# A change to a kernel

A Trainium2 kernel in raw Bass. Each change is traced through the code before it is run; then its result is given, and at the end why.

## The inputs

From the reference program:

~~~python
D_MODEL = 1024
BATCH = 1
SEQ = 2048
DEPTH = 1
DEC_BATCH = 1
DEC_SEQ = 64
PAST_LEN = 2048
CHUNK = 64
WINDOW = 128
WIN_CHUNKS = WINDOW // CHUNK
SWA_ROWS = min(WINDOW, PAST_LEN)
HEAD_DIM = 64
N_HEADS_A = D_MODEL // HEAD_DIM
N_KV_A = N_HEADS_A // 4
Q_PER_KV = N_HEADS_A // N_KV_A
D_ATTN = N_HEADS_A * HEAD_DIM
D_KV = N_KV_A * HEAD_DIM
D_SSD = D_MODEL
SSD_HEAD_DIM = 64
N_HEADS_B = D_SSD // SSD_HEAD_DIM
N_GROUPS = 2
HEADS_PER_GROUP = N_HEADS_B // N_GROUPS
D_STATE = 128
CONV_W = 4
D_CONV = D_SSD + 2 * N_GROUPS * D_STATE
SSD_CHUNK = 64
N_BUCKETS = 32
MAX_DISTANCE = 128
EPS = 1e-6
NEG_INF = -1e30
SPLITS = (D_ATTN, D_KV, D_KV, D_ATTN, D_CONV, D_SSD, N_HEADS_B, D_MODEL, D_MODEL)
D_IN = 2 * D_ATTN + 2 * D_KV + D_CONV + D_SSD + N_HEADS_B + 2 * D_MODEL
kernel_name = 'hybrid_swa_sink_ssd_streaming_step'
_drawn_inputs = setup_inputs
def setup_inputs(seed: int = 0) -> dict:
    key = jax.random.key(seed)
    ks = jax.random.split(key, 24)
    def nrm(k, shape, s=1.0):
        return s * jax.random.normal(k, shape, jnp.float32)
    dt0 = jnp.exp(jax.random.uniform(ks[14], (DEPTH, N_HEADS_B), jnp.float32, math.log(1e-3), math.log(1e-1)))
    return {
        'x_prompt': nrm(ks[0], (BATCH, SEQ, D_MODEL)),
        'x_sample': nrm(ks[1], (DEC_BATCH, DEC_SEQ, D_MODEL)),
        'cache_k': nrm(ks[2], (DEPTH, DEC_BATCH, SWA_ROWS, N_KV_A, HEAD_DIM)),
        'cache_v': nrm(ks[3], (DEPTH, DEC_BATCH, SWA_ROWS, N_KV_A, HEAD_DIM)),
        'state_conv': nrm(ks[4], (DEPTH, DEC_BATCH, CONV_W - 1, D_CONV)),
        'state_ssm': nrm(ks[5], (DEPTH, DEC_BATCH, N_HEADS_B, SSD_HEAD_DIM, D_STATE), 0.3),
        'rel_table': nrm(ks[6], (N_BUCKETS, N_HEADS_A), 0.5),
        'norm_w': 1.0 + nrm(ks[7], (DEPTH, D_MODEL), 0.1),
        'w_in': nrm(ks[8], (DEPTH, D_MODEL, D_IN), D_MODEL ** -0.5),
        'q_norm_w': 1.0 + nrm(ks[9], (DEPTH, HEAD_DIM), 0.1),
        'k_norm_w': 1.0 + nrm(ks[10], (DEPTH, HEAD_DIM), 0.1),
        'sinks': nrm(ks[11], (DEPTH, N_HEADS_A), 0.5),
        'conv_w': nrm(ks[12], (DEPTH, CONV_W, D_CONV), CONV_W ** -0.5),
        'conv_b': nrm(ks[13], (DEPTH, D_CONV), 0.02),
        'dt_bias': dt0 + jnp.log(-jnp.expm1(-dt0)),
        'a_log': jnp.log(jax.random.uniform(ks[15], (DEPTH, N_HEADS_B), jnp.float32, 1.0, 16.0)),
        'd_skip': 1.0 + nrm(ks[16], (DEPTH, N_HEADS_B), 0.1),
        'ssd_norm_w': 1.0 + nrm(ks[17], (DEPTH, D_SSD), 0.1),
        'w_o_attn': nrm(ks[18], (DEPTH, D_ATTN, D_MODEL), D_ATTN ** -0.5),
        'w_o_ssd': nrm(ks[19], (DEPTH, D_SSD, D_MODEL), D_SSD ** -0.5),
        'w_out': nrm(ks[20], (DEPTH, D_MODEL, D_MODEL), D_MODEL ** -0.5),
    }
def setup_inputs(seed=0):
    import zlib
    import numpy as np
    out = dict(_drawn_inputs(seed))
    spreads = {}
    factors = {'rel_table': 2.927, 'q_norm_w': 8.0, 'sinks': 64.0}
    for name, (base, spread) in spreads.items():
        noise = np.random.default_rng([zlib.crc32(name.encode()), seed]).standard_normal(out[name].shape)
        drawn = base * np.exp(spread * noise) if base else spread * noise
        out[name] = __import__('jax').numpy.asarray(drawn.astype(out[name].dtype))
    for name, factor in factors.items():
        out[name] = (out[name] * factor).astype(out[name].dtype)
    return out
~~~

## The kernel

This version passes the check below. Parts that the changes do not touch are left out, as marked.

~~~python
from contextlib import ExitStack
import numpy as np
import concourse.bass as bass
from concourse import mybir
FP32 = mybir.dt.float32
F32R = mybir.dt.float32r
ALU = mybir.AluOpType
ACT = mybir.ActivationFunctionType
AX = mybir.AxisListType
P = 128
D = 1024
KT = D // P
# ... lines 13 to 15 left out
CHUNK = 64
HEAD = 64
NKV = 4
NH = 16
PAIRS = NH // 2
# ... lines 21 to 23 left out
UNITS = 5
BLOCK = 424
BANK = 512
# ... lines 27 to 33 left out
COL_G = COL_DT + NH
def block_cols(b):
    return b * BLOCK, min(BLOCK, TOK - b * BLOCK)
def pieces():
    cut = [(*block_cols(b), b) for b in range(UNITS - 1)]
    last = (UNITS - 1) * BLOCK
    return cut + [(last, SEQ - last, UNITS - 1), (SEQ, SAMPLE, UNITS - 1)]
def spread(ap, n):
    return ap.unsqueeze(2).to_broadcast([ap.shape[0], ap.shape[1], n])
def split_matmul(pe, out, hi, lo, whi, wlo, first, last):
    pe.matmul(out, hi, whi, start=first, stop=False)
    pe.matmul(out, hi, wlo, start=False, stop=False)
    return pe.matmul(out, lo, whi, start=False, stop=last)
def project_inputs(nc, io):
    ctx = ExitStack()
    with ctx:
# ... lines 50 to 53 left out
        def sem(name):
            io.first_semaphores.append(nc.alloc_semaphore(name=name))
            return io.first_semaphores[-1]
        PASSES, NB, XR = 3, 352, 88
        PW = 2 * NB
        XT = PW // XR
        NX = PASSES * XT
        PAIR_COUNT = 28
        PRODUCTS = 7
        ALL = PASSES * PAIR_COUNT
        NREL = io.bucket_onehot.shape[1]
        NTT = TILES + 1
        NTH = NTT * NH
        SPLIT = SEQ - (PASSES - 1) * PW
        H0 = TAPS - 1
        hh = sb("hh", [P, PRODUCTS, 4, NB], F32R)
        hl = sb("hl", [P, PRODUCTS, 4, NB], F32R)
        hraw = sb("hraw", [P, 4, 4, NB])
# ... lines 72 to 77 left out
        part = sb("part", [P, 2, 4, NB])
# ... lines 79 to 81 left out
        q_keep = sb("q_keep", [P, NB])
        w_dt = sb("w_dt", [P, KT, 32])
        dt_a = sb("dt_a", [P, NTT, NH])
# ... lines 85 to 90 left out
        pick = sb("pick", [P, NH])
        dt_bias = sb("dt_bias", [P, NH])
        a_exp = sb("a_exp", [P, NH])
# ... lines 94 to 97 left out
        rel_tab = sb("rel_tab", [32, NH])
        onehot = sb("onehot", [32, NREL])
        x_ps = pb("x_ps", [P, 2, BANK])
        z_ps = pb("z_ps", [P, 2, BANK])
        q_ps = pb("q_ps", [P, BANK])
        r_ps = pb("r_ps", [P, BANK])
        xt = pb("xt", [P, 2, BANK])
        qs = xt
        xflat = xbuf[:, :, :].rearrange("p a n -> p (a n)")
        BLK = 4 * NB
        t3, t2 = (xflat[:, i * BLK:(i + 1) * BLK].rearrange("p (k n) -> p k n", k=4) for i in range(2))
        h11, h12, h21, h22 = (hraw[:, i] for i in range(4))
        RIGHT = [h11, h21, t2, h11, h12, t3, h22]
        hflat = hraw[:, :, :, :].rearrange("p a k n -> p (a k n)")
        def table(i):
            return hflat[:, i * NTH:(i + 1) * NTH].rearrange("p (m h) -> p m h", h=NH)
        t_1, t_2, t_3, dt, acs, to_end, total = (table(i) for i in range(7))
        acs_t = hflat[0:NH, 7 * NTH:7 * NTH + TOK]
# ... lines 116 to 118 left out
        dt_part = conv_flat.rearrange("p (a n) -> p a n", a=4)[:, 0:2, :]
# ... lines 120 to 127 left out
        h_copied = sem("h_copied")
# ... lines 129 to 132 left out
        params = sem("params")
        raw_loaded = [sem("raw_loaded0"), sem("raw_loaded1")]
        s_ready = sem("s_ready")
        whi_ready = sem("whi_ready")
        wlo_ready = sem("wlo_ready")
# ... lines 138 to 144 stand in the diff
        taps_step = sem("taps_step")
        taps_ready = sem("taps_ready")
        carried = sem("carried")
        row_ready = sem("row_ready")
        stored = [sem("stored0"), sem("stored1")]
# ... lines 150 to 154 left out
        rel_loaded = sem("rel_loaded")
        rel_mm = sem("rel_mm")
# ... lines 157 to 160 left out
        dt_mm, dt_kept, dt_turned, dt_added, dt_params, dt_chain, dt_act, acs_mm, acs_ready, exps_ready, acs_turned, \
            acs_copied, tables_out = (sem(n) for n in ("dt_mm dt_kept dt_turned dt_added dt_params dt_chain dt_act "
                                                       "acs_mm acs_ready exps_ready acs_turned acs_copied "
                                                       "tables_out").split())
        block = ctx.enter_context(nc.Block())
        Q_PAIRS, CONV_FIRST, CONV_PAIRS = 4, 6, 6
# ... lines 167 to 173 stand in the diff
        def kind_of(i):
            o = COLUMN_PAIRS[i]
            if o < Q_PAIRS:
                return "query"
            if o < 6:
# ... lines 179 to 182 left out
        def kind_at(n):
            return kind_of(n % PAIR_COUNT) if 0 <= n < ALL else None
# ... lines 185 to 192 left out
        RAW = [j for j in ORDER if j in (0, 1, 3, 4)]
        SUMMED = [j for j in ORDER if j not in RAW]
        def raw_lows_to(n, j):
            return len(RAW) * n + RAW.index(j) + 1
        def summed_lows_to(n, j):
            return len(SUMMED) * n + SUMMED.index(j) + 1
        def x_bank(n):
# ... lines 200 to 205 stand in the diff
        for n in range(ALL + 2):
            for m in ([n - 1] if kind_at(n - 1) in FUNC else []) + ([n - 2] if kind_at(n - 2) == "conv" else []):
                for f in (1, 0):
                    row_at[m, f] = len(row_at) + 1
        def rows_to(n):
            return max((v for (m, _), v in row_at.items() if m < n), default=0)
        def prepared(n):
            p, i = divmod(n, PAIR_COUNT)
            if p + 1 < PASSES and i in PREP:
                return XT * (p + 1) + PREP.index(i)
# ... lines 216 to 221 left out
        def tap_pieces(p):
            if p < PASSES - 1:
# ... lines 224 to 229 left out
        def x_slot(g):
            return g % 4 if g < XT else g % 2
        def x_buffer(g):
            return xin4[x_slot(g)]
        def xs_buffer(g):
            return pre_flat[:, 0:D] if g < XT and g % 2 else xbuf[:, 2, :]
# ... lines 236 to 241 left out
        def sum_target(n, f, side):
            p, i = divmod(n, PAIR_COUNT)
            c = side * NB
            if kind_of(i) in ("query", "copy"):
                return [(row[:, n % 2, f, c:c + NB], 0, NB)]
            if kind_of(i) != "conv" or p < PASSES - 1 or side == 0:
                return [(pre[:, n % 2, f, H0 + c:H0 + c + NB], 0, NB)]
            cut = SPLIT - NB
            return [(pre[:, n % 2, f, H0 + c:H0 + c + cut], 0, cut),
                    (pre[:, n % 2, f, 2 * H0 + c + cut:2 * H0 + c + NB], cut, NB)]
# ... lines 252 to 257 left out
                at += n
            return out
        @block.sync
        def _(sp):
            def load_raw(n):
# ... lines 263 to 269 stand in the diff
                before = [e for e in range(g) if x_slot(e) == x_slot(g)]
                if before:
                    sp.wait_ge(xs_ready, before[-1] + 1)
                after(sp, hlo_ready, PRODUCTS * (g // XT))
                for r, src in x_parts(g):
                    sp.dma_start(x_buffer(g)[r:r + src.shape[0], :], src).then_inc(x_loaded[x_slot(g)], 16)
            def store(n):
                p, i = divmod(n, PAIR_COUNT)
                if kind_of(i) in ("query", "copy"):
                    sp.wait_ge(summed, 4 * n + 4)
# ... lines 280 to 284 left out
            def store_sums(n):
                p, i = divmod(n, PAIR_COUNT)
                sp.wait_ge(sums_kept, Q_PAIRS * p + i + 1)
                for f in range(2):
                    for side in range(2):
                        r = 32 * (2 * f + side)
                        c = p * PW + side * NB
                        sp.dma_start(io.q_sums[4 * i + 2 * f:4 * i + 2 * f + 2, c:c + NB],
                                     q_keep[r:r + 2, :]).then_inc(sums_out, 16)
# ... lines 294 to 299 left out
            sp.dma_start(rel_tab[:, :], io.rel_table).then_inc(rel_loaded, 16)
            sp.dma_start(onehot[:, :], io.bucket_onehot).then_inc(rel_loaded, 16)
            load_raw(0)
            sp.wait_ge(zeroed, 1)
            with nc.allow_non_contiguous_dma(reason="sixteen columns"):
                sp.dma_start(w_dt[:, :, 0:NH], io.w_in[:, COL_DT:COL_DT + NH].rearrange("(k p) n -> p k n", p=P))\
                    .then_inc(w_dt_loaded, 16)
            for g in range(4, XT):
# ... lines 308 to 319 left out
            for h in range(2):
                sp.dma_start(io.rel_dram[:, h * 32:(h + 1) * 32, :],
                             onehot[0:NH, :].unsqueeze(1).to_broadcast([NH, 32, NREL])).then_inc(rel_out, 16)
            for n in range(ALL):
                p, i = divmod(n, PAIR_COUNT)
                if n + 2 < ALL:
                    load_raw(n + 2)
                if n + 2 < ALL and prepared(n + 2) is not None:
# ... lines 328 to 343 stand in the diff
                            for j in range(TAPS - 1):
                                sp.dma_start(io.new_conv[stream][j, :].rearrange("(c p) -> p c", p=P),
                                             tails[:, stream, :, j]).then_inc(tails_out, 16)
            store(ALL - 1)
            sp.wait_ge(rel_out, 32)
            sp.wait_ge(tables_out, 32)
            sp.wait_ge(tails_out, 2 * (TAPS - 1) * 16)
            sp.wait_ge(sums_out, 64 * Q_PAIRS * PASSES)
            sp.wait_ge(stored[0], 16 * (ALL // 2))
            sp.wait_ge(stored[1], 16 * (ALL // 2))
        @block.gpsimd
        def _(pool):
# ... lines 356 to 365 left out
            def split_lo(n, j):
                pool.wait_ge(whi_ready, products_to(n, j))
                pool.tensor_tensor(wl[:, j], left(n, j), wh[:, j].bitcast(FP32), ALU.subtract).then_inc(wlo_ready, 1)
# ... lines 369 to 378 left out
            for g in range(XT):
# ... lines 380 to 388 left out
            for n in range(ALL):
                for j in RAW:
                    if n + 1 < ALL:
# ... lines 392 to 395 left out
        def _(act):
# ... lines 397 to 400 left out
            def split_hi(n, j):
                if j in (0, 1, 3):
                    act.wait_ge(raw_loaded[n % 2], 16 * (n // 2 + 1))
                else:
                    act.wait_ge(s_ready, 4 * n + {5: 1, 4: 2, 2: 3, 6: 4}[j])
# ... lines 406 to 412 stand in the diff
                after(act, product_done, products_to(p * PAIR_COUNT - 1, j) if p else 0)
                act.activation(hh[:, j], RIGHT[j], ACT.Copy).then_inc(hhi_ready, 1)
            def square(g):
                act.wait_ge(x_loaded[x_slot(g)], x_arrived(g))
                after(act, mean_ready, g - 3)
                if g >= XT:
                    act.wait_ge(xt_ready, 2 * g)
                    act.wait_ge(hlo_ready, PRODUCTS * (g // XT))
                after(act, squares, g)
                junk = conv_flat[0:XR, 0:D] if g < XT else xbuf[0:XR, 2, :]
# ... lines 423 to 429 stand in the diff
            def function_row(n, f):
                act.wait_ge(summed, 4 * n + (4 if f == 0 else 3))
                after(act, stored[n % 2], 16 * (n // 2))
                act.activation(row[:, n % 2, f, :], pre[:, n % 2, f, H0:H0 + PW], FUNC[kind_at(n)])\
                    .then_inc(row_ready, 1)
            def tap0(n, f):
# ... lines 436 to 448 left out
                if p == PASSES - 1:
# ... lines 450 to 453 left out
                act.wait_ge(summed, 4 * n + (4 if f == 0 else 3))
# ... lines 455 to 460 left out
            def last_conv(n):
                return max(m for m in range(n) if kind_at(m) == "conv")
# ... lines 463 to 474 left out
            def from_bank(g):
                return xt[:, g, 0:NTH].rearrange("p (m h) -> p m h", h=NH)
            def dt_exps():
# ... lines 478 to 480 left out
                act.wait_ge(hlo_ready, PRODUCTS * PASSES)
# ... lines 482 to 488 left out
            def end_exps():
                act.wait_ge(dt_chain, 17)
                act.activation(to_end, t_2, ACT.Exp).then_inc(exps_ready, 1)
            def acs_rows(b):
                n = min(4 * P, TOK - 4 * b * P)
# ... lines 494 to 514 stand in the diff
            for n in range(ALL):
                p, i = divmod(n, PAIR_COUNT)
                first_conv, second_conv = kind_at(n - 1) == "conv", kind_at(n - 2) == "conv"
                def high(j):
                    m = n - 1 if j == 4 else n
                    if 0 <= m and m + 1 < ALL:
                        split_hi(m + 1, j)
                    if 0 <= m and m % PAIR_COUNT == LAST and m + 1 < ALL:
                        h_high(m // PAIR_COUNT + 1, j)
                if n:
                    finish_pair(n - 1)
                    high(4)
                if prepared(n) is not None:
# ... lines 528 to 560 stand in the diff
            function_row(ALL - 1, 0)
        @block.vector
        def _(dve):
            dve.memset(w_dt[:, :, :], 0.0).then_inc(zeroed, 1)
            dve.memset(dt_a[:, :, :], 0.0).then_inc(zeroed, 1)
            dve.wait_ge(const_ready, 3)
            for k in range(4):
                last_pick = dve.tensor_copy(pick[32 * k:32 * k + 32, :], ident[32 * k:32 * k + 32, 32 * k:32 * k + NH])
            last_pick.then_inc(zeroed, 1)
            def normalise(g):
                dve.wait_ge(rstd_ready, g + 1)
                after(dve, xt_ready, 2 * g - 2 if g < XT else 2 * g)
                dve.tensor_scalar(xs_buffer(g)[0:XR, :], x_buffer(g)[0:XR, :], stat[0:XR, g % 4, 2:3], None,
                                  ALU.mult).then_inc(xs_ready, 1)
            def weigh(g):
                p, i = divmod(g, XT)
                side, c = i // 4, i % 4 * XR
                if g == 0:
                    dve.wait_ge(norm_w_loaded, 16)
                for h in range(2):
                    dve.wait_ge(xt_ready, 2 * g + h + 1)
                    after(dve, hlo_ready, PRODUCTS * p)
                    dve.tensor_tensor(hraw[:, 2 * h + side, :, c:c + XR],
                                      xt[:, h, 0:4 * XR].rearrange("p (k n) -> p k n", k=4),
                                      spread(norm_w[:, 4 * h:4 * h + 4], XR), ALU.mult).then_inc(h_copied, 1)
            def weight_sums(n):
                a = w_raw[:, n % 2]
# ... lines 588 to 594 stand in the diff
                dve.wait_ge(s_ready, 4 * n + 2)
                dve.tensor_tensor(ws[:, 0], a21, a11, ALU.subtract).then_inc(s_ready, 1)
                dve.wait_ge(s_ready, 4 * n + 3)
                dve.tensor_tensor(ws[:, 2], a12, ws[:, 0], ALU.subtract).then_inc(s_ready, 1)
            def summed_low(n, j):
                if n < ALL:
# ... lines 601 to 610 stand in the diff
                dve.wait_ge(t_ready, 4 * p + 2)
                dve.tensor_tensor(t2, h22, h12, ALU.subtract).then_inc(t_ready, 1)
            def last_right_sum(p):
                dve.wait_ge(hlo_ready, PRODUCTS * p + 1)
                dve.wait_ge(t_ready, 4 * p + 3)
                dve.tensor_tensor(h11, h21, t2, ALU.subtract).then_inc(t_ready, 1)
            def h_low(p, j):
                dve.wait_ge(hhi_ready, products_to(p, j))
                dve.tensor_tensor(hl[:, j], RIGHT[j], hh[:, j].bitcast(FP32), ALU.subtract).then_inc(hlo_ready, 1)
            def total_of(n, f, side, bank, k, j):
                dve.wait_ge(product_done, products_to(n, j))
                dve.wait_ge(part_copied, 4 * n + k + 1)
                other = part_of(n, k)
                for to, a, b in sum_target(n, f, side):
                    ins = dve.tensor_tensor(to, bank[:, a:b], other[:, a:b], ALU.add)
                ins.then_inc(summed, 1)
            def free_target(n, f):
                if kind_at(n) in ("query", "copy"):
                    after(dve, stored[n % 2], 16 * (n // 2))
                    return
                for m in range(n - 2, -1, -2):
                    if kind_at(m) in FUNC:
                        dve.wait_ge(row_ready, row_at[m, f])
                        return
                    if kind_at(m) == "conv":
                        dve.wait_ge(tap0_ready, taps_before(m, f, len(tap_pieces(m // PAIR_COUNT))))
# ... lines 637 to 647 stand in the diff
                c = channel_tile(n, f)
                line = pre[:, n % 2, f, :]
                for k, (at, w, to) in enumerate(tap_pieces(p)):
                    count = taps_before(n, f, k)
# ... lines 652 to 659 left out
                if p < PASSES - 1:
# ... lines 661 to 664 left out
            def square_row(n):
                p, i = divmod(n, PAIR_COUNT)
                dve.wait_ge(summed, 4 * n + 4)
# ... lines 668 to 672 left out
            def keep_sums(n):
                p, i = divmod(n, PAIR_COUNT)
                dve.wait_ge(q_summed, Q_PAIRS * p + i + 1)
                after(dve, sums_out, 64 * (Q_PAIRS * p + i))
                dve.tensor_copy(q_keep[:, :], qs[:, 0, 0:NB]).then_inc(sums_kept, 1)
            def keep_dt(p):
                if p:
                    dve.wait_ge(row_ready, rows_to(PAIR_COUNT * (p - 1) + DT_PAIR - 2))
# ... lines 681 to 687 stand in the diff
                dve.wait_ge(zeroed, 2)
                for m, r, n, c in dt_rows_of(p):
                    i = m - p * PW // P
                    dve.tensor_tensor(dt_a[r:r + n, m, :], qs[r:r + n, 0, i * NH:(i + 1) * NH], dt_bias[r:r + n, :],
                                      ALU.add).then_inc(dt_added, 1)
# ... lines 693 to 695 left out
            def softplus():
# ... lines 697 to 708 left out
                chain(dve.scalar_tensor_tensor(dt_a[:, :, :], dt, -1.0,
                                               a_exp[:, :].unsqueeze(1).to_broadcast([P, NTT, NH]),
                                               ALU.mult, ALU.mult), 15)
                chain(dve.memset(dt_a[SAMPLE:P, TILES, :], 0.0), 16)
            def after_cumulation():
                dve.wait_ge(acs_ready, 1)
                dve.wait_ge(exps_ready, 1)
                chain(dve.tensor_tensor(t_2, xt[:, 1, 0:NTH].rearrange("p (m h) -> p m h", h=NH), acs, ALU.subtract), 17)
            for g in range(XT):
                normalise(g)
                if g:
# ... lines 720 to 735 stand in the diff
                p, i = divmod(n, PAIR_COUNT)
# ... lines 737 to 748 stand in the diff
                    h_low(p + 1, 0)
                    last_right_sum(p + 1)
                free_target(n, 0)
# ... lines 752 to 784 stand in the diff
            pe.wait_ge(const_ready, 6)
            def transpose_x(g, h):
                pe.wait_ge(xs_ready, g + 1)
                after(pe, h_copied, 2 * g - 1 + h)
                if g >= XT:
                    pe.wait_ge(sums_kept, Q_PAIRS * (g // XT))
                for k in range(4):
                    mm = pe.transpose(xt[:, h, k * XR:(k + 1) * XR],
                                      xs_buffer(g)[0:XR, (4 * h + k) * P:(4 * h + k + 1) * P], ident[0:XR, 0:XR])
                mm.then_inc(xt_ready, 1)
# ... lines 795 to 801 stand in the diff
                    pe.wait_ge(slo_ready, summed_lows_to(n, j))
                if i == 0:
# ... lines 804 to 815 stand in the diff
                out = bank[:, 0:NB]
                for k in range(4):
                    pe.matmul(out, wh[:, j, k], hh[:, j, k], start=first and k == 0, stop=False, skip_group_check=more)
                    pe.matmul(out, wh[:, j, k], hl[:, j, k], start=False, stop=False, skip_group_check=more)
                    mm = pe.matmul(out, wl[:, j, k], hh[:, j, k], start=False, stop=k == 3, skip_group_check=more)
                mm.then_inc(product_done, 1)
            def query_sums(n):
# ... lines 823 to 827 left out
                    pe.wait_ge(dt_added, 6 * (p + 1))
                for f in range(2):
                    for side in range(2):
                        r = 32 * (2 * f + side)
# ... lines 832 to 848 stand in the diff
                flat = dt_part[:, :, :].rearrange("p a n -> p (a n)")
                for m, r, n, c in dt_rows_of(p):
                    i = m - p * PW // P
                    mm = pe.matmul(qs[r:r + n, 0, i * NH:(i + 1) * NH], flat[:, c:c + n], pick[:, :],
                                   start=True, stop=True)
                mm.then_inc(dt_turned, 1)
            def cumulate():
                pe.wait_ge(dt_chain, 16)
                pe.wait_ge(sums_kept, Q_PAIRS * PASSES)
# ... lines 858 to 860 left out
                pe.matmul(xt[:, 1, 0:NTH], ones[:, :], flat, start=True, stop=True).then_inc(acs_mm, 1)
            def acs_turn(b):
                pe.wait_ge(exps_ready, 2)
                after(pe, acs_copied, b - 1)
# ... lines 865 to 876 stand in the diff
                for j in ORDER:
                    product(n, j)
                    if j == 1:
# ... lines 880 to 898 stand in the diff
def arrived(m, slot, dmas=1):
    return 8 * dmas * (m + 2 - slot)
class TokenTile:
    def __init__(self, m):
# ... lines 903 to 906 left out
def load_split_weights(w_dram, raw, w_hi, w_lo, loaded, hi_ready, lo_ready):
# ... lines 908 to 913 left out
    def high(act, q):
        act.wait_ge(loaded[q % 2], 16 * (q // 2 + 1))
        act.activation(w_hi[:, :, q * QUARTER:(q + 1) * QUARTER], raw[:, q % 2], ACT.Copy).then_inc(hi_ready, 1)
    def low(eng, q):
        eng.wait_ge(hi_ready, q + 1)
        eng.wait_ge(loaded[q % 2], 16 * (q // 2 + 1))
        eng.tensor_tensor(w_lo[:, :, q * QUARTER:(q + 1) * QUARTER], raw[:, q % 2],
                          w_hi[:, :, q * QUARTER:(q + 1) * QUARTER].bitcast(FP32), ALU.subtract)\
            .then_inc(lo_ready, 1)
    return load, high, low
def attend(nc, io):
    ctx = ExitStack()
    with ctx:
# ... lines 927 to 930 left out
        def sem(name):
            return io.semaphores.enter_context(nc.semaphore("a_" + name))
# ... lines 933 to 962 left out
        q_stat = sb("q_stat", [P, 2, 2, NH])
        half = sb("half", [P, NH])
# ... lines 965 to 980 left out
        S = {n: sem(n) for n in names.split()}
# ... lines 982 to 990 left out
        NREL = io.bucket_onehot.shape[1]
# ... lines 992 to 1006 left out
        def feature_rows(first, n, col, cols):
            return io.proj[first:first + n, :, bass.ds(col, cols)].rearrange("t p n -> p t n")
# ... lines 1009 to 1111 left out
        def _(pool):
# ... lines 1113 to 1134 left out
            def low(m, slot, g):
                t = TokenTile(m)
                pool.wait_ge(S["athi_ready"], NKV * m + g + 1)
                pool.tensor_tensor(at_lo[:, slot, 2 * g:2 * g + 2, 0:t.n], at[:, 2 * g:2 * g + 2, 0:t.n],
                                   at_hi[:, slot, 2 * g:2 * g + 2, 0:t.n].bitcast(FP32), ALU.subtract)\
# ... lines 1140 to 1159 left out
        def _(act):
            for h in range(2):
                act.dma_start(bias[h * CHUNK:(h + 1) * CHUNK, :, :],
                              bass.AP(io.rel_dram.tensor, h * CHUNK * NREL + CHUNK - 1,
                                      [[NREL - 1, CHUNK], [2 * CHUNK * NREL, PAIRS], [1, P]]))\
# ... lines 1165 to 1212 left out
            def high(m, slot, g):
                t = TokenTile(m)
                act.wait_ge(S["at_ready"], NKV * m + g + 1)
                after(act, S["proj_done"], m - 1)
                act.activation(at_hi[:, slot, 2 * g:2 * g + 2, 0:t.n], at[:, 2 * g:2 * g + 2, 0:t.n], ACT.Copy)\
                    .then_inc(S["athi_ready"], 1)
# ... lines 1219 to 1230 left out
            def step(m, slot):
# ... lines 1232 to 1234 left out
                if has_prev(m):
                    high(m - 1, 1 - slot, 3)
# ... lines 1237 to 1244 left out
                high(m, slot, 0)
# ... lines 1246 to 1248 left out
                high(m, slot, 1)
# ... lines 1250 to 1256 left out
                high(m, slot, 2)
# ... lines 1258 to 1263 left out
            high(TILES, 0, 3)
# ... lines 1265 to 1537 left out
def scan_states(nc, io):
    ctx = ExitStack()
    with ctx:
# ... lines 1541 to 1544 left out
        def sem(name):
            return io.semaphores.enter_context(nc.semaphore("s_" + name))
        G = 2
        GH = NH // G
# ... lines 1549 to 1559 left out
        acs_b = sb("acs_b", [P, NH, P])
        mix = sb("mix", [P, 2, NH, P])
# ... lines 1562 to 1577 left out
        tables = sb("tables", [P, 4, NTT, NH])
# ... lines 1579 to 1587 left out
        x_ps = pb("x_ps", [P, BANK])
# ... lines 1589 to 1599 left out
        S = {n: sem(n) for n in names.split()}
# ... lines 1601 to 1622 left out
        def _(sp):
# ... lines 1624 to 1655 left out
            sp.dma_start(tables[:, :, :, :].rearrange("p i m h -> p (i m h)"), io.dt_tables[:, 0:4 * NTT * NH]).then_inc(S["tables_in"], 16)
# ... lines 1657 to 1699 left out
        def _(pool):
# ... lines 1701 to 1733 left out
            def low(m, slot, g):
# ... lines 1735 to 1737 left out
                pool.tensor_tensor(y_lo[:, slot, k, 0:t.n],
                                   yg[:, g * GF:(g + 1) * GF].rearrange("p (k n) -> p k n", k=GT)[:, :, 0:t.n],
                                   y_hi[:, slot, k, 0:t.n].bitcast(FP32), ALU.subtract).then_inc(S["ylo_ready"], 1)
# ... lines 1741 to 1779 left out
        def _(act):
            def decays(m, slot):
# ... lines 1782 to 1785 left out
                for h in range(NH):
# ... lines 1787 to 1828 left out
            def high(m, slot, g):
                t = TokenTile(m)
                v = yg[:, g * GF:(g + 1) * GF].rearrange("p (k n) -> p k n", k=GT)[:, :, 0:t.n]
                act.wait_ge(S["yg_ready"], 2 * m + g + 1)
                after(act, S["run_done"], 4 * m - 4)
                act.activation(y_hi[:, slot, g * GT:(g + 1) * GT, 0:t.n], v, ACT.Copy).then_inc(S["yhi_ready"], 1)
                after(act, S["ysum_ready"], m)
                act.activation(y_sq[:, g * GF:(g + 1) * GF].rearrange("p (k n) -> p k n", k=GT)[:, :, 0:t.n], v,
                               ACT.Square).then_inc(S["ysq_ready"], 1)
# ... lines 1838 to 1858 left out
            def step(m, slot):
# ... lines 1860 to 1864 left out
                high(m, slot, 0)
# ... lines 1866 to 1869 left out
                high(m, slot, 1)
# ... lines 1871 to 1881 left out
        def _(dve):
            def low_w(q):
                dve.wait_ge(S["w_hi_ready"], q + 1)
                dve.scalar_tensor_tensor(w_lo[:, q, :], raw[q % 4], norm_w[:, q:q + 1], w_hi[:, q, :].bitcast(FP32),
                                         ALU.mult, ALU.subtract).then_inc(S["w_lo_ready"], 1)
# ... lines 1887 to 2131 left out
def project_out(nc, io):
    ctx = ExitStack()
    with ctx:
# ... lines 2135 to 2138 left out
        def sem(name):
            return io.semaphores.enter_context(nc.semaphore("o_" + name))
# ... lines 2141 to 2152 left out
        S = {n: sem(n) for n in names.split()}
# ... lines 2154 to 2210 left out
        def _(act):
            def high(m, slot):
                t = TokenTile(m)
                after(act, S["product_ready"], 2 * m - 2)
                for h in range(2):
                    act.wait_ge(S["turned"], 2 * m + h + 1)
                    act.activation(halves(m_hi[:, slot], h, t.n),
                                   t_ps[:, h, :].rearrange("p (k n) -> p k n", k=4)[:, :, 0:t.n], ACT.Copy)\
                        .then_inc(S["hi_ready"], 1)
            high(0, 0)
            for q in range(4):
                high_w(act, q)
            def step(m, slot):
                if not (isinstance(m, int) and m == TILES):
                    high(m + 1, 1 - slot)
            steps(act, step)
        @block.vector
        def _(dve):
            def low(m, slot):
                t = TokenTile(m)
                for h in range(2):
                    dve.wait_ge(S["hi_ready"], 2 * m + h + 1)
                    dve.tensor_tensor(halves(m_lo[:, slot], h, t.n),
                                      t_ps[:, h, :].rearrange("p (k n) -> p k n", k=4)[:, :, 0:t.n],
                                      halves(m_hi[:, slot], h, t.n).bitcast(FP32), ALU.subtract)\
# ... lines 2236 to 2286 left out
_OUTS = [(1, SEQ, D), (1, SAMPLE, D), (1, 1, P, NKV, HEAD), (1, 1, P, NKV, HEAD), (1, 1, TAPS - 1, NCONV),
         (1, 1, NH, HEAD, NSTATE), (1, 1, P, NKV, HEAD), (1, 1, P, NKV, HEAD), (1, 1, TAPS - 1, NCONV),
         (1, 1, NH, HEAD, NSTATE)]
def bucket_onehot():
# ... lines 2291 to 2294 left out
    onehot = np.zeros((32, 3 * CHUNK), np.float32)
    onehot[bucket, np.arange(rel.size)] = 1
    return onehot
class Arrays:
    pass
def build(nc, ins, outs):
# ... lines 2301 to 2323 left out
    io.q_sums = scratch("q_sums", [NH, TOK])
    io.rel_dram = scratch("rel_dram", [NH, CHUNK, 3 * CHUNK])
    io.branch = scratch("branch_rows", [TOK, D])
    io.acs_dram = scratch("acs_dram", [NH, TOK])
    io.dt_tables = scratch("dt_tables", [P, 5 * (TILES + 1) * NH])
# ... lines 2329 to 2351 left out
~~~

## The check

Each version is built for the chip and then run in the instruction-level simulator with its race detector on. The run must end, and the outputs must be finite and agree with the reference within bounds. A version can fail by a data race, a semaphore race, a deadlock, NaN or inf, wrong values, a read of memory that it has not written, or a refusal by the build. The simulator fills memory that was never written with NaN and refuses most reads of bytes that still belong to an earlier tile.

## Change 1, to the kernel above

~~~diff
--- before.py
+++ after.py
@@ -138,7 +138,6 @@
         slo_ready = sem("slo_ready")
         product_done = sem("product_done")
         part_copied = sem("part_copied")
-        u_minus_p = sem("u_minus_p")
         summed = sem("summed")
         hist_ready = sem("hist_ready")
         tap0_ready = sem("tap0_ready")
@@ -167,7 +166,7 @@
         PREP = [6, 8, 10, 12, 14, 16, 18, 20]
         DT_PAIR = 22
         LAST = PAIR_COUNT - 1
-        ORDER = [0, 1, 3, 2, 6, 5, 4]
+        ORDER = [0, 1, 5, 2, 6, 3, 4]
         PLACE = [ORDER.index(j) for j in range(PRODUCTS)]
         COLUMN_PAIRS = [0, 1, 2, 3, 4, 5, 10, 6, 11, 7, 12, 8, 13, 9, 14, 16, 15, 17, 18, 19, *range(20, PAIR_COUNT)]
         FUNC = {"silu": ACT.Silu, "sigmoid": ACT.Sigmoid}
@@ -200,6 +199,8 @@
             return x_ps[:, n % 2, :]
         def z_bank(n):
             return z_ps[:, n % 2, :]
+        def dt_bank(p, side):
+            return qs[:, side, :] if p else (x_bank(1), z_bank(1))[side]
         def part_of(n, k):
             return part[:, n % 2, k, :]
         row_at = {}
@@ -263,7 +264,7 @@
                 i = n % PAIR_COUNT
                 after(sp, wlo_ready, len(RAW) * (n - 1))
                 if n >= 2:
-                    sp.wait_ge(slo_ready, summed_lows_to(n - 2, 5))
+                    sp.wait_ge(slo_ready, summed_lows_to(n - 2, 6))
                 sp.dma_start(w_raw[:, n % 2], io.w_in[:, column(i):column(i) + 2 * P]
                              .rearrange("(k p) n -> p k n", p=P)).then_inc(raw_loaded[n % 2], 16)
             def load_x(g):
@@ -328,16 +329,16 @@
                     load_x(prepared(n + 2))
                 if n and kind_at(n - 1) != "conv":
                     store(n - 1)
-                    if kind_at(n - 1) == "query":
-                        store_sums(n - 1)
+                if kind_at(n - 2) == "query":
+                    store_sums(n - 2)
                 if kind_at(n - 2) == "conv":
                     store(n - 2)
-                if p == PASSES - 1 and i == 13:
+                if p == PASSES - 1 and i == 14:
                     sp.wait_ge(exps_ready, 2)
                     sp.dma_start(io.dt_tables[:, 0:4 * NTH], hflat[:, 3 * NTH:7 * NTH]).then_inc(tables_out, 16)
                     sp.wait_ge(acs_copied, UNITS)
                     sp.dma_start(io.acs_dram[:, :], acs_t).then_inc(tables_out, 16)
-                if p == PASSES - 1 and i == 19:
+                if n == ALL - 2:
                     sp.wait_ge(carried, 2 * CONV_PAIRS * PASSES)
                     with nc.allow_non_contiguous_dma(reason="three rows, one value a partition"):
                         for stream in range(2):
@@ -406,7 +407,9 @@
                 after(act, product_done, products_to(n - 1, j) if n else 0)
                 act.activation(wh[:, j], left(n, j), ACT.Copy).then_inc(whi_ready, 1)
             def h_high(p, j):
-                if j in (0, 1, 6):
+                if j in (0, 1):
+                    act.wait_ge(h_copied, 2 * XT * p + XT)
+                elif j == 6:
                     act.wait_ge(h_copied, 2 * XT * (p + 1))
                 else:
                     act.wait_ge(t_ready, 4 * p + {5: 1, 4: 2, 2: 3, 3: 4}[j])
@@ -423,7 +426,7 @@
                 act.activation(junk, x_buffer(g)[0:XR, :], ACT.Square, accum_out=stat[0:XR, g % 4, 0:1])\
                     .then_inc(squares, 1)
             def copy_part(n, k):
-                j, bank = [(0, x_bank(n)), (3, z_bank(n)), (2, x_bank(n)), (4, x_bank(n))][k]
+                j, bank = [(0, x_bank(n)), (5, z_bank(n)), (2, x_bank(n)), (4, x_bank(n))][k]
                 act.wait_ge(product_done, products_to(n, j))
                 after(act, summed, 4 * (n - 2) + [1, 3, 2, 4][k])
                 act.activation(part_of(n, k), bank[:, 0:NB], ACT.Copy).then_inc(part_copied, 1)
@@ -494,21 +497,25 @@
                 act.wait_ge(acs_turned, b + 1)
                 act.activation(acs_t[:, 4 * b * P:4 * b * P + n], xt[0:NH, b % 2, 0:n], ACT.Copy)\
                     .then_inc(acs_copied, 1)
-            square(0)
-            square(1)
+            for g in range(4):
+                square(g)
+            split_hi(0, 0)
+            split_hi(0, 1)
+            square(4)
+            square(5)
             act.wait_ge(rel_mm, 1)
             act.activation(onehot[0:NH, :], q_ps[0:NH, 0:NREL], ACT.Copy).then_inc(rel_copied, 1)
-            for g in range(2, XT):
-                square(g)
-                if g == 5:
-                    split_hi(0, 0)
-                    split_hi(0, 1)
-                    split_hi(0, 3)
-            split_hi(0, 2)
-            for j in ORDER:
+            square(6)
+            h_high(0, 0)
+            square(7)
+            h_high(0, 1)
+            for j in (5, 2, 6, 3):
+                split_hi(0, j)
+            for j in (5, 2):
                 h_high(0, j)
-                if j in (6, 5, 4):
-                    split_hi(0, j)
+            split_hi(0, 4)
+            for j in (6, 3, 4):
+                h_high(0, j)
             act.wait_ge(params, 16 * (2 * TAPS))
             def finish_pair(n):
                 copy_part(n, 3)
@@ -528,33 +535,33 @@
                     square(prepared(n))
                 copy_part(n, 0)
                 high(0)
-                if kind_at(n - 1) in FUNC:
-                    function_row(n - 1, 1)
                 if first_conv:
                     tap0(n - 1, 1)
                 high(1)
-                if kind_at(n - 1) in FUNC:
-                    function_row(n - 1, 0)
                 if first_conv:
                     tap0(n - 1, 0)
                 copy_part(n, 1)
-                high(3)
+                high(5)
+                if kind_at(n - 1) in FUNC:
+                    function_row(n - 1, 1)
                 copy_part(n, 2)
                 high(2)
+                if kind_at(n - 1) in FUNC:
+                    function_row(n - 1, 0)
                 if second_conv:
                     conv_silu(n - 2, 1)
                 high(6)
                 if second_conv:
                     conv_silu(n - 2, 0)
-                high(5)
+                high(3)
                 if p == PASSES - 1 and i == 2:
                     dt_exps()
-                if p == PASSES - 1 and i == 6:
+                if p == PASSES - 1 and i == 7:
                     decay_exps()
-                if p == PASSES - 1 and i == 7:
+                if p == PASSES - 1 and i == 8:
                     end_exps()
-                if p == PASSES - 1 and i in (8, 9, 10):
-                    for b in range(2 * (i - 8), min(2 * (i - 8) + 2, UNITS)):
+                if p == PASSES - 1 and i in (9, 10, 11):
+                    for b in range(2 * (i - 9), min(2 * (i - 9) + 2, UNITS)):
                         acs_rows(b)
             finish_pair(ALL - 1)
             function_row(ALL - 1, 1)
@@ -588,7 +595,7 @@
                 a11, a12, a21, a22 = a[:, 0:4, 0:P], a[:, 4:8, 0:P], a[:, 0:4, P:2 * P], a[:, 4:8, P:2 * P]
                 dve.wait_ge(raw_loaded[n % 2], 16 * (n // 2 + 1))
                 if n:
-                    dve.wait_ge(slo_ready, summed_lows_to(n - 1, 5))
+                    dve.wait_ge(slo_ready, summed_lows_to(n - 1, 6))
                 dve.tensor_tensor(ws[:, 1], a11, a21, ALU.subtract).then_inc(s_ready, 1)
                 dve.wait_ge(s_ready, 4 * n + 1)
                 dve.tensor_tensor(a21, a21, a22, ALU.add).then_inc(s_ready, 1)
@@ -601,10 +608,11 @@
                     dve.wait_ge(whi_ready, products_to(n, j))
                     dve.tensor_tensor(wl[:, j], ws[:, {2: 0, 5: 1, 6: 2}[j]], wh[:, j].bitcast(FP32), ALU.subtract)\
                         .then_inc(slo_ready, 1)
-            def right_sums(p):
+            def first_right_sum(p):
                 dve.wait_ge(h_copied, 2 * XT * (p + 1))
                 dve.wait_ge(xt_ready, 2 * XT * (p + 1))
                 dve.tensor_tensor(t3, h22, h12, ALU.subtract).then_inc(t_ready, 1)
+            def right_sums(p):
                 dve.wait_ge(t_ready, 4 * p + 1)
                 dve.wait_ge(dt_mm, 2 * p + 2)
                 dve.tensor_tensor(h12, h12, h11, ALU.subtract).then_inc(t_ready, 1)
@@ -637,11 +645,7 @@
                         dve.wait_ge(carried, 2 * conv_index(m) + 2 - f)
                         return
             def finish_pair(n):
-                p4, u4 = part_of(n, 1), part_of(n, 3)
-                dve.wait_ge(part_copied, 4 * n + 4)
-                dve.tensor_tensor(p4, u4, p4, ALU.subtract).then_inc(u_minus_p, 1)
-                dve.wait_ge(u_minus_p, n + 1)
-                total_of(n, 1, 1, z_bank(n), 1, 5)
+                total_of(n, 1, 1, x_bank(n), 1, 4)
                 total_of(n, 0, 1, r_ps, 3, 6)
             def taps(n, f):
                 p = n // PAIR_COUNT
@@ -681,7 +685,7 @@
                 for side in range(2):
                     dve.wait_ge(dt_mm, 2 * p + side + 1)
                     after(dve, dt_turned, p)
-                    dve.tensor_copy(dt_part[:, side, :], qs[:, side, 0:NB]).then_inc(dt_kept, 1)
+                    dve.tensor_copy(dt_part[:, side, :], dt_bank(p, side)[:, 0:NB]).then_inc(dt_kept, 1)
             def add_dt(p):
                 dve.wait_ge(dt_turned, p + 1)
                 dve.wait_ge(dt_params, 32)
@@ -720,16 +724,20 @@
                     weigh(g - 1)
                 if g == 4:
                     weight_sums(0)
+            h_low(0, 0)
             weigh(XT - 1)
-            keep_dt(0)
+            first_right_sum(0)
+            h_low(0, 1)
+            summed_low(0, 5)
+            h_low(0, 5)
             right_sums(0)
-            for j in ORDER:
-                h_low(0, j)
-                if j == 0:
-                    last_right_sum(0)
-            for j in SUMMED:
-                summed_low(0, j)
-            add_dt(0)
+            summed_low(0, 2)
+            h_low(0, 2)
+            summed_low(0, 6)
+            h_low(0, 6)
+            last_right_sum(0)
+            h_low(0, 3)
+            h_low(0, 4)
             dve.memset(pre[:, :, :, 0:H0], 0.0).then_inc(zeroed, 1)
             dve.wait_ge(params, 16 * (2 * TAPS))
             for n in range(ALL):
@@ -737,12 +745,18 @@
                 turn = p + 1 < PASSES and i == LAST
                 if n:
                     finish_pair(n - 1)
+                if kind_at(n - 2) == "query":
+                    keep_sums(n - 2)
+                if n == 0:
+                    keep_dt(0)
+                if n == 1:
+                    add_dt(0)
                 if i == 0 and p:
-                    h_low(p, 5)
+                    h_low(p, 6)
+                    h_low(p, 3)
+                    h_low(p, 4)
                 if n + 1 < ALL:
                     weight_sums(n + 1)
-                if i == 0 and p:
-                    h_low(p, 4)
                 if kind_at(n - 1) == "query":
                     square_row(n - 1)
                 if turn:
@@ -752,33 +766,32 @@
                 total_of(n, 0, 0, q_ps, 0, 1)
                 if kind_at(n - 1) == "conv":
                     taps(n - 1, 1)
+                summed_low(n + 1, 5)
                 if n and prepared(n - 1) is not None:
                     weigh(prepared(n - 1))
                 summed_low(n + 1, 2)
                 if kind_at(n - 1) == "conv":
                     taps(n - 1, 0)
                 if turn:
-                    for j in (1, 3, 2):
+                    for j in (1, 5):
                         h_low(p + 1, j)
                 if p + 1 < PASSES and i == DT_PAIR:
                     keep_dt(p + 1)
+                    first_right_sum(p + 1)
                     right_sums(p + 1)
                 if p + 1 < PASSES and i == DT_PAIR + 1:
                     add_dt(p + 1)
                 if p == PASSES - 1 and i == 5:
                     softplus()
-                if p == PASSES - 1 and i == 7:
+                if p == PASSES - 1 and i == 8:
                     after_cumulation()
-                if kind_at(n - 1) == "query":
-                    keep_sums(n - 1)
                 summed_low(n + 1, 6)
                 if prepared(n) is not None:
                     normalise(prepared(n))
                 free_target(n, 1)
-                total_of(n, 1, 0, z_bank(n), 2, 5)
-                summed_low(n + 1, 5)
+                total_of(n, 1, 0, z_bank(n), 2, 3)
                 if turn:
-                    h_low(p + 1, 6)
+                    h_low(p + 1, 2)
             finish_pair(ALL - 1)
         @block.tensor
         def _(pe):
@@ -795,7 +808,7 @@
             def product(n, j):
                 p, i = divmod(n, PAIR_COUNT)
                 x, z = x_bank(n), z_bank(n)
-                bank, first = [(x, True), (q_ps, True), (x, False), (z, True), (x, False), (z, False), (r_ps, True)][j]
+                bank, first = [(x, True), (q_ps, True), (x, False), (z, False), (x, False), (z, True), (r_ps, True)][j]
                 if j in RAW:
                     pe.wait_ge(wlo_ready, raw_lows_to(n, j))
                 else:
@@ -804,12 +817,13 @@
                     pe.wait_ge(hlo_ready, products_to(p, j))
                 if j == 0:
                     after(pe, part_copied, 4 * (n - 2) + 4)
-                if j in (2, 4, 5):
-                    pe.wait_ge(part_copied, 4 * n + {2: 1, 5: 2, 4: 3}[j])
+                    after(pe, summed, 4 * (n - 2) + 3)
+                if j in (2, 3, 4):
+                    pe.wait_ge(part_copied, 4 * n + {2: 1, 3: 2, 4: 3}[j])
                 if j == 1:
                     after(pe, summed, 4 * (n - 1) + 1)
-                if j == 3:
-                    after(pe, summed, 4 * (n - 2) + 3)
+                if j == 5:
+                    after(pe, summed, 4 * (n - 2) + 2)
                 if j == 6:
                     after(pe, summed, 4 * (n - 1) + 4)
                 more = not first
@@ -832,17 +846,16 @@
                         mm = pe.matmul(qs[r:r + 32, 0, 0:NB], heads[:, :], conv_acc[:, f, side * NB:(side + 1) * NB],
                                        start=True, stop=True)
                 mm.then_inc(q_summed, 1)
-            def dt_products(p):
+            def dt_products(p, side):
                 pe.wait_ge(w_dt_loaded, 16)
-                pe.wait_ge(h_copied, 2 * XT * (p + 1))
+                pe.wait_ge(h_copied, 2 * XT * p + XT * (side + 1))
                 after(pe, sums_kept, Q_PAIRS * p)
                 after(pe, dt_added, 6 * p)
-                for side in range(2):
-                    for h in range(2):
-                        for k in range(4):
-                            mm = pe.matmul(qs[32 * k:32 * k + 32, side, 0:NB], w_dt[:, 4 * h + k, :],
-                                           hraw[:, 2 * h + side, k, :], start=(h == 0), stop=(h == 1))
-                    mm.then_inc(dt_mm, 1)
+                for h in range(2):
+                    for k in range(4):
+                        mm = pe.matmul(dt_bank(p, side)[32 * k:32 * k + 32, 0:NB], w_dt[:, 4 * h + k, :],
+                                       hraw[:, 2 * h + side, k, :], start=(h == 0), stop=(h == 1))
+                mm.then_inc(dt_mm, 1)
             def dt_turn(p):
                 pe.wait_ge(dt_kept, 2 * p + 2)
                 pe.wait_ge(zeroed, 3)
@@ -865,12 +878,14 @@
                 for m in range(4 * b, min(4 * b + 4, NTT)):
                     mm = pe.transpose(xt[0:NH, b % 2, (m % 4) * P:(m % 4 + 1) * P], acs[:, m, :], ident[:, :])
                 mm.then_inc(acs_turned, 1)
-            pe.wait_ge(rel_loaded, 32)
-            pe.matmul(q_ps[0:NH, 0:NREL], rel_tab[:, :], onehot[:, :], start=True, stop=True).then_inc(rel_mm, 1)
             for g in range(XT):
                 transpose_x(g, 0)
                 transpose_x(g, 1)
-            dt_products(0)
+                if g == 4:
+                    pe.wait_ge(rel_loaded, 32)
+                    pe.matmul(q_ps[0:NH, 0:NREL], rel_tab[:, :], onehot[:, :], start=True, stop=True).then_inc(rel_mm, 1)
+                    dt_products(0, 0)
+            dt_products(0, 1)
             pe.wait_ge(rel_copied, 1)
             for n in range(ALL):
                 p, i = divmod(n, PAIR_COUNT)
@@ -880,19 +895,20 @@
                         if n and prepared(n - 1) is not None:
                             transpose_x(prepared(n - 1), 0)
                             transpose_x(prepared(n - 1), 1)
-                        if n == 0:
-                            dt_turn(0)
                         if p + 1 < PASSES and i == DT_PAIR:
-                            dt_products(p + 1)
+                            dt_products(p + 1, 0)
+                            dt_products(p + 1, 1)
                         if p + 1 < PASSES and i == DT_PAIR + 1:
                             dt_turn(p + 1)
-                        if p == PASSES - 1 and i == 6:
+                        if p == PASSES - 1 and i == 7:
                             cumulate()
-                        if p == PASSES - 1 and i in (8, 9, 10):
-                            for b in range(2 * (i - 8), min(2 * (i - 8) + 2, UNITS)):
+                        if p == PASSES - 1 and i in (9, 10, 11):
+                            for b in range(2 * (i - 9), min(2 * (i - 9) + 2, UNITS)):
                                 acs_turn(b)
-                    if j == 2 and kind_at(n - 1) == "query":
+                    if j == 4 and kind_at(n - 1) == "query":
                         query_sums(n - 1)
+                    if j == 4 and n == 0:
+                        dt_turn(0)
 def after(eng, sem, count):
     if not (isinstance(count, int) and count <= 0):
         eng.wait_ge(sem, count)
~~~

### Trace

1. Hunks in order.
- `u_minus_p` is removed.
- `ORDER` becomes `[0, 1, 5, 2, 6, 3, 4]`, so `SUMMED` is 5, 2, 6; `RAW` stays 0, 1, 3, 4.
- `dt_bank` is new: `x_bank(1)`/`z_bank(1)` for pass 0, `qs[:, side]` after.
- `load_raw` and `weight_sums` wait on low 6.
- `store_sums` moves to `n - 2`; the table and tail stores move later.
- `h_high` for 0 and 1 waits `2 * XT * p + XT`.
- `copy_part` k=1 takes product 5 from z.
- The ACT prologue is reordered, as are function rows and exps.
- `first_right_sum` is split off.
- `finish_pair` reads `x_bank(n)` with part 1.
- `keep_dt` reads `dt_bank`.
- The DVE prologue and loop are reordered; `keep_sums` moves to `n - 2`.
- Bank and start tables in `product`, and its waits, change.
- `dt_products(p, side)` waits `2 * XT * p + XT * (side + 1)`.
- The PE prologue, `query_sums` and `dt_turn` positions change.

2. Does the algebra still hold? Product 0 is a11·h11, 1 is a12·h21, 2 the (a21+a22−a11)·t2 term, 5 is (a11−a21)·t3, 4 the (a21+a22)(h12−h11) term. Product 3 uses h21−t2, the negated Winograd factor, so it is added. x holds 0, then 0+2, then 0+2+4. z holds 5, then 5+3. Totals: q + part 0; z(5+3) + part 2; x(0+2+4) + part 1 (product 5 alone); r + part 3. These are the four Winograd outputs, so the values agree. `first` True for 5 and False for 3 starts z in the right place.

3. Do counters follow issue order? ACT issues 0, 1, 5, 2, 6, 3 and then 4 at the next pair; its prologue issues split_hi 0, 1, 5, 2, 6, 3, 4 and h_high 0, 1, 5, 2, 6, 3, 4. DVE h_low runs 0, 1, 5, 2, 6, 3, 4 in the prologue. At a turn it runs 0, 1, 5, 2, then 6, 3, 4 in the next trip. Low sums run 5, 2, 6. All match `PLACE`.

4. Can the prologue hang? ACT after square(5) waits `rel_mm`. PE issues that after transposes of g=4, which need xs_ready 5 and h_copied 8, that is normalise(4) and weigh(3). Square(4) is already issued. `h_high(0, 0)` then needs h_copied 8, available from weigh(3), and DVE's `h_low(0, 0)` follows normalise(7). Square(7) precedes `h_high(0, 1)`, not anything it needs. The visible waits make no cycle. The pool's first splits (lines 380 to 388) and SP lines 308 to 319 are left out, so their place is not judged.

5. Does the turn hang? At n=27, `h_low(1, 5)` needs ACT `high(5)`, which needs product(27,5), whose waits are `slo_ready` 82 and summed 4·25+2. `h_low(1, 2)` at the end needs t_ready 7, set at i=22. In trip 28, `h_low(1, 4)` needs product(27,4), which waits part_copied 4·27+3. Each is issued earlier, so this progresses.

6. Is pass 0's borrowed bank safe? `dt_products(0, side)` writes x bank 1 and z bank 1; product(1,0) has nonpositive counts for both `after` waits. PE, however, executes `dt_turn(0)` after product(0,4), with `pe.wait_ge(dt_kept, 2 * p + 2)`, so both DVE copies are complete first. `add_dt(0)` at n=1 waits dt_turned 1 before `square_row(0)`; that ordering also precedes query_sums through dt_added 6.

7. `finish_pair` is the next place. `total_of(n, 1, 1, x_bank(n), 1, 4)` waits product_done for product 4 and part_copied 4n+2. ACT's `copy_part(n, 3)` reads the same `x_bank(n)` after the same product and raises part_copied to 4n+4. Who orders these two reads? The removed `dve.wait_ge(part_copied, 4 * n + 4)` did; the remaining 4n+2 does not. For n=0, both become ready on product_done 7, and DVE needs only part_copied 2. The Trainium skill's PSUM page says that two engines on one bank and quadrant collide, reads against reads included. Both read all 128 partitions of the bank, so this is an unordered bank conflict on every pair. Reuse of the bank itself is closed: product(n+2,0) waits both part_copied 4n+4 and summed 4n+3.

8. `dt_products` for p ≥ 1. The new wait is `pe.wait_ge(h_copied, 2 * XT * p + XT * (side + 1))`. With XT = 8, p = 1, side 0 that is 24. The target is `qs[:, 0, :]`, which is `xt[:, 0]`, the bank the transposes use. The last preparation is g = 15, from i = 20: PE runs transpose_x(15, ·) in trip 21, and DVE runs `weigh(15)` in trip 21 after `summed_low(22, 5)`. weigh(15) reads `xt[:, 0, 0:352]` for h=0, raising h_copied to 31, then `xt[:, 1]`, to 32. The old wait was 32; the new one for side 0 is already met when transpose_x(15, 1) passed its own wait of 30.

9. Does anything else bring PE behind weigh(15) before trip 22, j=1? PE's intervening waits on DVE are these:
- product(21,6): summed 84, from `finish_pair(20)`.
- product(22,0): summed 83 and part_copied 84.
- product(22,1): summed 85, from `total_of(21, 0, 0, ...)`, which DVE issues before weigh(15).
- Product(21,4) waits part_copied 87 from ACT; ACT's preceding `high(5)` needs s_ready 89 from `weight_sums(22)`, also before weigh(15).
- wlo counts for (22,0) and (22,1) come through split_hi in ACT trip 21, needing only raw data and product_done.
- In `dt_products`, sums_kept 4 and dt_added 6 are old.

So no edge reaches PE. The start matmuls of `dt_products(1, 0)` overwrite `xt[:, 0]` columns 0 to 351 while weigh(15), h=0, is unordered with them. The read of hraw side 0 is fine at 24, but the write target needed 31. The same occurs at p=2 with 40 against 47.

10. Side 1 waits 32 at p=1, closing bank 1. In step 8 the p=0 form at count 8 stays safe because its target is x bank 1, not xt.

11. Remaining places. `first_right_sum` writes only t3 after xt_ready; `right_sums` keeps the dt_mm wait before overwriting h12, and `last_right_sum` follows it. `square_row` after `add_dt(0)` closes dt_part reuse. `keep_sums(n - 2)` precedes `square_row(n - 1)`; query_sums' own guard on sums_kept lies in lines 823 to 827, left out. cumulate at i=7, `after_cumulation` and `end_exps` at 8 and acs_turn at 9 keep their chain.

12. Weighing. Counters, algebra and visible progress hold. Two accesses lost their ordering: the ACT and DVE reads of `x_bank(n)` at every pair, met first, and the PE write of `xt[:, 0]` against weigh(15) in pass 0's trip 22. The second is a plain read/write race. A pass would require the detector to ignore read/read bank sharing and the second, unordered pair. The forecast is a data race.

Verdict before the run: it fails with a data race (chance of passing: 9 in 100).

### Result

The version failed with a data race.

~~~text
PsumBankConflict: PSUM bank conflict (core 0): DVE READ(x_ps) and the earlier Activation READ(x_ps) both use PSUM bank 0, partitions 0-31, and nothing orders them: the earlier instruction is Activation instruction #33 and engine DVE is only synchronized with Activation instructions through #31.
Prior Instruction I-1495 : ACT Activation wait:S[product_done]>=7 out=[dt.float32@part_set+1056:[[2816, 128], [1, 352]]] in=[dt.float32@x_ps_set:[[1024, 128], [1, 352]], 0, 1, 0] func=ActivationFunctionType.Copy  update:S[part_copied]++1
Current Instruction I-5128 : DVE TensorTensor wait:S[part_copied]>=2 out=[dt.float32@row_set+1056:[[2816, 128], [1, 352]]] in=[dt.float32@x_ps_set:[[1024, 128], [1, 352]], dt.float32@part_set+352:[[2816, 128], [1, 352]]] op=AluOpType.add  update:S[summed]++1
~~~

## Trying a fix

Step 7 found this: Activation #33 is `copy_part(0, 3)` and DVE `total_of(0, 1, 1, ...)` waits `part_copied` 2, so the message's "through #31" misses #33, the fourth copy. Step 9's `dt_products` write of `xt[:, 0]` against `weigh` is the second lost ordering; both are mended.

~~~diff
--- before.py
+++ after.py
@@ -646,4 +646,5 @@
                         return
             def finish_pair(n):
+                dve.wait_ge(part_copied, 4 * n + 4)
                 total_of(n, 1, 1, x_bank(n), 1, 4)
                 total_of(n, 0, 1, r_ps, 3, 6)
@@ -849,5 +850,5 @@
             def dt_products(p, side):
                 pe.wait_ge(w_dt_loaded, 16)
-                pe.wait_ge(h_copied, 2 * XT * p + XT * (side + 1))
+                pe.wait_ge(h_copied, 2 * XT * (p + 1) if p else XT * (side + 1))
                 after(pe, sums_kept, Q_PAIRS * p)
                 after(pe, dt_added, 6 * p)
~~~

Waiting for 4n+4 places the DVE read after ACT's last read of `x_bank(n)`. The next total already needs that count, and the `summed` 4n+3 that is now held back is awaited by ACT only behind `copy_part(n, 3)` and by PE only behind product(n,4), so no cycle is added. For p of 1 and 2 `dt_products` waits 32 and 48, after both `weigh` reads; DVE issues those one trip earlier. Pass 0 keeps its early start. Left-out guards around `query_sums` and the convolution remain the risk, since the first stop came at pair 0, but the visible reorderings hold. Chance of passing: 80 in 100.

The patched version passed the check.

The pass confirms the wait for count 4n+4; the `dt_products` hunk was never run alone, so it is not proven, and nothing was run on a chip. The patch cures the fault and gives up the overlap of the two reads and side 0's earlier start in passes 1 and 2. The cause's "so" is false: count 2 does not explain #31, which is `split_hi(1, 6)`, awaited through `whi_ready` in `summed_low(1, 6)`.

## Why change 1 failed

The deciding rule, in the message and in the Trainium skill's page on PSUM, is that two engines must not use one bank and quadrant together, reads included. Before the change the DVE total read z, after a wait for the fourth copy.

A chip is exposed too: the page measures VectorE-read against ScalarE-read raising `PSUM_COLLISION`, mostly with wrong data, when the streams overlap. This kernel on a chip is not run.

The trace in hindsight. Step 7 decided it: the counts 2 and 7 for n = 0 and the read-against-read rule hold. Its statement that the removed wait ordered "these two reads" is not exact, nor is step 12's that these reads "lost their ordering": before the change no DVE total read `x_bank(n)`, so this pair of reads is new. The removed wait would have ordered it.

Step 9's list of PE's waits on DVE is not complete. It omits the `slo_ready` waits of products 5, 2 and 6 of pair 21 (64 to 66, raised in DVE's trip 20) and product(21,5)'s wait on `summed` 78 (raised in trip 19). All of these come before weigh(15), so the finding stands.

Steps 8 and 9 recount correctly: 24 against 31 at p = 1, and 40 against 47 at p = 2. That second fault did not show in the first run, which stopped at pair 0. In the patched version side 0 waits 32 and 48, which closes it by the code; a version with the first fault mended and this one left in is not run.

Step 4 leaves the Pool order open and step 11 leaves the query_sums guard open, both on left-out lines; step 6 leans on a dt_added wait whose condition is left out. The patched version passed with all three unchanged.

To carry over. When a change moves a PSUM access to another bank or removes a wait before one, list every other engine that reads or writes the same bank and quadrant, and find the wait that orders each such pair of accesses. When a wait count is lowered, check the readers of the written bank as well as the operands.
